# A change to a kernel

A Trainium2 kernel in raw Bass. Each change is traced through the code before it is run; then its result is given, and at the end why.

## The inputs

From the reference program:

~~~python
D_MODEL = 1024
BATCH = 1
SEQ = 256
DEPTH = 2
D_MIX = D_MODEL
HEAD_DIM = 64
RET_HEADS = 4
RET_WIDTH = RET_HEADS * HEAD_DIM
RET_CHUNK = 128
ROPE_BASE = 10000.0
NSA_HEADS = 8
NSA_KV_HEADS = 2
NSA_GROUP = NSA_HEADS // NSA_KV_HEADS
NSA_WIDTH = NSA_HEADS * HEAD_DIM
NSA_KV_WIDTH = NSA_KV_HEADS * HEAD_DIM
CMP_LEN = 32
CMP_STRIDE = 16
SEL_LEN = 64
N_SELECT = 16
WINDOW = 512
NSA_QBLOCK = 64
N_BRANCH = 3
FORCE_SCORE = 1.0e4
LRU_WIDTH = D_MIX - RET_WIDTH - NSA_WIDTH
LRU_BLOCKS = 4
LRU_BLOCK_DIM = LRU_WIDTH // LRU_BLOCKS
CONV_WIDTH = 4
LRU_C = 8.0
DEEPNORM_ALPHA = (2.0 * DEPTH) ** 0.25
DEEPNORM_BETA = (8.0 * DEPTH) ** -0.25
LN_EPS = 1e-5
IN_SIZES = (RET_WIDTH,) * 4 + (NSA_WIDTH,) + (NSA_KV_WIDTH,) * 6 + (NSA_WIDTH, NSA_HEADS * N_BRANCH, LRU_WIDTH, LRU_WIDTH)
D_IN = sum(IN_SIZES)
IN_SPLIT_POINTS = tuple(int(v) for v in np.cumsum(IN_SIZES)[:-1])
N_MIXERS = 2
DSW_GROUPS = ((128, 1), (512, 4), (2048, 16))
DSW_N_GROUPS = len(DSW_GROUPS)
def setup_inputs(seed=0):
    out = dict(first_inputs(seed))
    for name, value in second_inputs(seed + 1).items():
        if name != "x":
            out[name + "_2"] = value
    return out
def setup_inputs(seed=0):
    import zlib
    import numpy as np
    out = dict(_drawn_inputs(seed))
    spreads = {}
    factors = {'nsa_cmp_pos': 4.6,
     'lru_conv_b': 4.727,
     'lru_b_a': 8.0,
     'lru_b_x': 8.0,
     'norm_mix_2': 6.167,
     'norm_ffn_2': 3.516,
     'a_q_gain_2': 8.0,
     'a_k_gain_2': 8.0,
     'b_q_gain_2': 8.0,
     'b_k_gain_2': 8.0}
    for name, (base, spread) in spreads.items():
        noise = np.random.default_rng([zlib.crc32(name.encode()), seed]).standard_normal(out[name].shape)
        drawn = base * np.exp(spread * noise) if base else spread * noise
        out[name] = __import__('jax').numpy.asarray(drawn.astype(out[name].dtype))
    for name, factor in factors.items():
        out[name] = (out[name] * factor).astype(out[name].dtype)
    return out
~~~

## The kernel

This version passes the check below. Parts that the changes do not touch are left out, as marked.

~~~python
import math
from contextlib import ExitStack
import numpy as np
import concourse.bass as bass
from concourse import mybir
S = 256
TT = S // 128
D = 1024
KD = D // 128
HD = 64
LAYERS = 2
D_IN = 3352
D_FF = 4096
RET_HEADS, NSA_HEADS, NSA_GROUPS, DSW_GROUPS, DSW_HEADS, MOBA_HEADS = 4, 8, 2, 3, 8, 16
# ... lines 15 to 17 left out
COL = dict(rq=0, rk=256, rv=512, rg=768, nq=1024, nkc=1536, nvc=1664, nks=1792, nvs=1920,
           nkw=2048, nvw=2176, ng=2304, ngl=2816, lx=2840, lg=3096)
# ... lines 20 to 24 left out
    half = HD // 2
# ... lines 26 to 55 left out
def build(nc, dram, out):
    F = mybir.dt.float32
    FR = mybir.dt.float32r
# ... lines 59 to 63 left out
    FIRST = {}
    def add_blocks(name, w, row0, rows, col_list, form, use):
        FIRST.setdefault(name, len(BLOCKS))
        for c0, n in col_list:
            BLOCKS.append(dict(w=w, row0=row0, kts=rows // 128, c0=c0, n=n, form=form, use=use,
                               first=True, last=True, act0=0, name=name))
    IN_COLS = [(COL["nq"], 512), (COL["nkc"], 512)]
    for l in range(LAYERS):
# ... lines 72 to 80 stand in the diff
        FIRST[f"down{l}"] = len(BLOCKS)
        for c in range(2):
            for k in range(4):
                BLOCKS.append(dict(w=dram["ffn_w2_2"][l], row0=k * D, kts=8, c0=512 * c, n=512, form="tok",
                                   use="residual", first=k == 0, last=k == 3, act0=8 * k, name=f"down{l}"))
# ... lines 86 to 111 left out
    def freed(b, half):
        before = sum(d["last"] for d in BLOCKS[:b])
        return before - bank(b, half) + half + 1 if paired(b) else before + 1
    def used(c):
        return sum(j < BLOCKS[b]["kts"] // 4 - 1 for b, j in CHUNKS[:c + 1])
    ACTS = [8, 8, 8, 8, 8, 0, 8, 8, 0, 8]
    X0, Y0, X1, Y1, DSW_U, DSW_Y, FFN0_U, MOBA_U, MOBA_Y, FFN1_U = range(10)
    LRU_CHUNK = [0, 1, 0, 1, 0, 0, 0, 0, 0, 0]
    ACT0 = [sum(ACTS[:i]) // 2 for i in range(11)]
    TRANS0 = [sum(1 if c else n // 2 for n, c in zip(ACTS[:i], LRU_CHUNK)) for i in range(10)]
    UNIT0 = [0, 16, 32, 40]
    PCH0 = [0, 16, 32, 56]
    STG0 = [0, 8, None, 16]
# ... lines 125 to 137 left out
    with ctx:
        def sb(name, shape, dt=F):
            return ctx.enter_context(nc.sbuf_tensor(name, shape, dt))
        def sem(name):
            return ctx.enter_context(nc.semaphore(name))
        x = sb("x_res", [128, TT, D])
        y = sb("y_tok", [128, TT, D])
        act_hi = sb("act_hi", [128, KD, S], FR)
        act_lo = sb("act_lo", [128, KD, S], FR)
# ... lines 147 to 149 left out
        ident = sb("ident", [128, 128])
# ... lines 151 to 161 left out
        conv_w = sb("conv_w", [128, LAYERS, 2, 4])
        lru_v = sb("lru_v", [128, LAYERS, 4, 2])
        lru_hb = sb("lru_hb", [128, LAYERS, 2, 2])
        lru_sp = sb("lru_sp", [128, LAYERS * 2])
        lam_exp = sb("lam_exp", [128, LAYERS * 2])
# ... lines 167 to 180 left out
        with nc.sbuf_tensor("area", [128, AREA], F) as area:
            pass
        hid = ctx.enter_context(nc.sbuf_tensor("hid", [128, 2, 32, S], FR))
# ... lines 184 to 186 left out
        def cut(at, n, pattern=None, **sizes):
            v = area[:, at:at + n]
            return v.rearrange(pattern, **sizes) if pattern else v
        proj = cut(0, TT * 2840, "p (t n) -> p t n", t=TT)
        R = TT * 2840
# ... lines 192 to 194 left out
        ret_T = cut(R + 1536, 1024, "p (c n) -> p c n", c=4)
        lru_w = cut(R + 2560, 2048, "p (k c n) -> p k c n", k=4, c=2)
# ... lines 197 to 210 left out
        BLK, CW, LRU_T = R - 4864, R - 3840, R - 1792
        v_bd = cut(BLK, 512, "p (h n) -> p h n", h=8)
        k_bd = cut(BLK + 512, 64, "p (g e n) -> p g e n", g=2, e=2)
        k_c2 = cut(BLK + 576, 128, "p (c n) -> p c n", c=2)
# ... lines 215 to 225 stand in the diff
        dil_P = cut(10240, 4608, "p (s n) -> p s n", s=4)
        dil_PT = cut(14848, 2304, "p (s n) -> p s n", s=6)
        block_st = cut(14848, 256, "p (s n) -> p s n", s=8)
# ... lines 229 to 233 left out
        ps = [ctx.enter_context(nc.psum_tensor(f"ps{i}", [128, 512], F)) for i in (0, 1)]
        ps_mid = ctx.enter_context(nc.psum_tensor("ps_mid", [128, 2560], F))
        ps23, ps4, ps5, ps6 = ps_mid[:, 0:1024], ps_mid[:, 1024:1536], ps_mid[:, 1536:2048], ps_mid[:, 2048:2560]
# ... lines 237 to 243 stand in the diff
        w_hi_done = sem("w_hi_done")
        w_lo_done = sem("w_lo_done")
        w_used = sem("w_used")
        acc_ready = sem("acc_ready")
        acc_free = [sem("acc_free0"), sem("acc_free1")]
# ... lines 249 to 257 left out
        y_ready = sem("y_ready")
# ... lines 259 to 261 left out
        at_ps = sem("at_ps")
        at_hi = sem("at_hi")
        at_lo = sem("at_lo")
# ... lines 265 to 272 left out
        stg_ps = sem("stg_ps")
        stg_a = sem("stg_a")
# ... lines 275 to 278 left out
        ro_ps = sem("ro_ps")
        rv_centred = sem("rv_centred")
        ro_squares = sem("ro_squares")
        tanh_done = sem("tanh_done")
# ... lines 283 to 296 left out
        ttr_done = sem("ttr_done")
# ... lines 298 to 302 left out
        t_ready = sem("t_ready")
# ... lines 304 to 309 stand in the diff
        ret_done = sem("ret_done")
# ... lines 311 to 322 left out
        x_new = sem("x_new")
        out_done = sem("out_done")
        lam_abs = sem("lam_abs")
        lam_e = sem("lam_e")
        dve_step = sem("dve_step")
        small_in = sem("small_in")
        lru_in = sem("lru_in")
# ... lines 330 to 344 left out
        def nsa_gate(i):
            return proj[:, i, COL["ng"]:COL["ng"] + 512]
# ... lines 347 to 363 left out
        last_block = {}
        for b, d in enumerate(BLOCKS):
            last_block[d["name"]] = b
        def blocks(name):
            return range(FIRST[name], last_block[name] + 1)
# ... lines 369 to 376 stand in the diff
            n = len(stage_plan(ph, p))
            return STG0[ph] + n * p + n
# ... lines 379 to 387 left out
        def operands(a, i):
# ... lines 389 to 394 stand in the diff
            return act_hi, p, act_lo, p
        block = ctx.enter_context(nc.Block())
        @block.sync
        def _(sp):
            for c, (b, j) in enumerate(CHUNKS):
# ... lines 400 to 403 left out
                for c0, at, n in pieces(b):
                    src = d["w"][r0:r0 + 512, c0:c0 + n].rearrange("(k p) n -> p k n", p=128)
# ... lines 406 to 415 left out
        def _(pool):
            def compression_operands(l):
                if l:
                    pool.wait_ge(y_ready, 2 * l)
                    pool.wait_ge(lru_y, l)
# ... lines 421 to 431 stand in the diff
                b = FIRST[f"in{l}"] + 1
                for half in range(2):
                    pool.wait_ge(acc_free[half], free_count(b) + 1)
                pool.wait_ge(relb_one, 1)
                for v in range(2):
                    c0 = COL[("nkc", "nvc")[v]]
                    for e in range(2):
                        ins = pool.tensor_copy(k_dup[:, v, :, :, 64 * e:64 * e + 64],
# ... lines 440 to 450 stand in the diff
                                e = n % 2
                                pool.dma_start(gate_w[64 * e:64 * e + 64, m, i, n // 2, 64 * e:64 * e + 64],
                                               dram[nm][m, n]).then_inc(gate_in, 16)
            pool.dma_start(ident[:, :], dram["c_ident"]).then_inc(ident_in, 16)
# ... lines 455 to 458 left out
            with nc.allow_non_contiguous_dma(reason="vectors of one element per partition"):
# ... lines 460 to 473 left out
                for l in range(LAYERS):
# ... lines 475 to 478 left out
                    for i, nm in enumerate(("ln_g", "ln_b")):
                        pool.dma_start(ln_v[:, i, :], dram[nm][l].partition_broadcast(128)).then_inc(ln_in, 16)
                        pool.dma_start(ln_f[:, i, :], dram[nm][l].rearrange("(c p) -> p c", p=128)).then_inc(ln_in, 16)
                for u in range(DSW_HEADS + MOBA_HEADS):
                    g = UNIT0[2] + u
                    if u < 4:
# ... lines 485 to 490 stand in the diff
                    else:
                        pool.wait_ge(ttr_done, g - 4 + 1)
                    if u < DSW_HEADS:
                        src = bass.AP(bias_vec.tensor, u * 384, [[1, 128], [16 * 384, 3], [1, S]])
                        dst = bias_of(u).rearrange("p (g n) -> p g n", g=3)
                    else:
                        src = bass.AP(bias_vec.tensor, (3 * 16 + u - DSW_HEADS) * 384, [[1, 128], [1, S]])
# ... lines 498 to 501 left out
        def _(pe):
# ... lines 503 to 513 left out
            def token_steps(b, half, ks):
# ... lines 515 to 519 left out
                for k in ks:
# ... lines 521 to 530 left out
                    if hidden:
                        ah = h_hi[:, d["act0"] + k, 128 * half:128 * half + 128]
                        al = h_lo[:, d["act0"] + k, 128 * half:128 * half + 128]
                    elif d["name"] == "mobao" and k < 4:
# ... lines 535 to 540 stand in the diff
                    wh, wl = w_hi[:, c % RING, k % 4, 0:n], w_lo[:, c % RING, k % 4, 0:n]
                    pe.matmul(o, ah, wh, start=first, stop=False)
                    pe.matmul(o, ah, wl, start=False, stop=False)
# ... lines 544 to 604 left out
            def gemms(name, count=None, halfway=None, after={}):
                for i, b in enumerate(blocks(name)[:count]):
                    if paired(b):
                        if i == 0:
                            pair(b, lambda: normalized_acts((name == "dsw") * 1, 1), (0, 1), 4)
                        continue
                    for j in range(2):
                        part(b, j, halfway=halfway if i == j == 0 else None)
                        if (i, j) in after:
                            after[i, j]()
                    if b == BIAS_BLOCK:
                        bias_vectors()
# ... lines 617 to 641 left out
            def transpose_acts(a, src, kts, chunks=None):
                for i in range(kts // 2) if chunks is None else chunks:
                    if a == X0 and i % 2 == 0:
                        pe.wait_ge(x_in[i // 2], 16)
                    for q in range(4):
                        k, t = 2 * i + q // 2, q % 2
                        mm = pe.transpose(bank_of(a, i)[:, 128 * q:128 * q + 128],
                                          src[:, t, 128 * k:128 * k + 128], ident[:, :])
# ... lines 650 to 659 stand in the diff
                pe.wait_ge(lru_th, l + 1)
                for c in range(2):
                    for q in range(4):
                        p, t = q // 2, q % 2
                        mm = pe.transpose((ps7, ps5)[c][:, 128 * q:128 * q + 128],
                                          rot[:, t, 256 * c + 128 * p:256 * c + 128 * p + 128], ident[:, :])
                    mm.then_inc(stg_ps, 1)
            def retention_scores(l, heads):
# ... lines 668 to 678 left out
            def retention_output(l):
                pe.wait_ge(rs_sb, RET_HEADS * l + RET_HEADS)
                pe.wait_ge(rv_centred, l + 1)
                for h in range(RET_HEADS):
                    v = lambda t: proj[:, t, COL["rv"] + 64 * h:COL["rv"] + 64 * h + 64]
                    o1 = ps7[:, 128 * h + 64:128 * h + 128]
                    pe.matmul(o1, ret_P[:, h, 128:256], v(0), start=True, stop=False)
                    pe.matmul(o1, ret_P[:, h, 256:384], v(1), start=False, stop=True)
                    mm = pe.matmul(ps7[:, 128 * h:128 * h + 64], ret_P[:, h, 0:128], v(0), start=True, stop=True)
                mm.then_inc(ro_ps, 1)
# ... lines 689 to 706 left out
            def nsa_weight_transposes(l, u):
# ... lines 708 to 710 left out
                for i, at in enumerate((S, 0, 128)):
                    mm = pe.transpose(ps4[:, 128 * i:128 * i + 128], nsa_weights(u)[:, at:at + 128], ident[:, :])
# ... lines 713 to 720 stand in the diff
                c0 = COL[("nvs", "nvw")[br]] + 64 * (c // 2)
# ... lines 722 to 808 left out
                def ahead(count):
                    for _ in range(count):
                        next(rest)
# ... lines 812 to 881 left out
                def ahead(count):
                    for _ in range(count):
                        next(rest)
# ... lines 885 to 953 left out
            def compressed_transposes(l):
                pe.wait_ge(cmp_weighted, l + 1)
                for t in range(TT):
                    mm = pe.transpose(ps7[:, 128 * t:128 * t + 128], cmp_L[:, 128 * t:128 * t + 128], ident[:, :])
                mm.then_inc(cmp_t, 1)
            def compressed_output(l, i):
                pe.wait_ge(cmp_pt, l + 1)
                for c in (2 * i, 2 * i + 1):
                    for e in range(2):
                        mm = pe.matmul(ps6[64 * e:64 * e + 64, S * (c % 2):S * (c % 2) + S], v_bd[:, 2 * c + e, :],
                                       cmp_PT, start=False, stop=i == 0 and c == 1)
                if i == 0:
                    mm.then_inc(o_ready, 1)
            def lru_gates(l):
                pe.wait_ge(gate_in, 16 * 8 * LAYERS)
                pe.wait_ge(lru_xc, 2 * l + 2)
                pe.wait_ge(cmp_pt, l + 1)
                for i in range(2):
                    for c in range(2):
                        mm = pe.matmul((ps7, ps5)[i][:, S * c:S * c + S], gate_w[:, l, i, c, :], lru_w[:, 0, c, :], start=True, stop=True)
                mm.then_inc(lru_z, 1)
            def hybrid(l):
# ... lines 976 to 987 left out
                rest = dense()
                def ahead(count):
                    for _ in range(count):
                        next(rest)
                ahead(4)
                nsa_transposes(l, (5,), 3)
                nsa_pair_scores(l, 0)
# ... lines 995 to 1004 stand in the diff
                    if u in small:
                        small[u]()
                    ahead(AHEAD_B[u])
                    if u % 2:
                        nsa_output(l, u // 2)
                        if u // 2 + 2 < 8:
# ... lines 1011 to 1019 stand in the diff
# ... lines 1020 to 1034 left out
        def _(act):
# ... lines 1036 to 1050 left out
            def take(b, half):
# ... lines 1052 to 1059 left out
                if d["use"] == "proj":
                    dst = proj if d["name"].startswith("in") else qkv
                    act.activation(dst[:, half, d["c0"]:d["c0"] + n], ps[at][:, 0:n], ACT.Copy,
                                   scale=1.0 if dst is proj else rstd[:, 0, half:half + 1]).then_inc(acc_free[at], 1)
                if d["use"] == "window":
                    act.activation(proj[:, half, d["c0"]:d["c0"] + 256], ps[at][:, 0:256], ACT.Copy)
                    act.activation(gate_c[:, half, :], ps[at][:, 256:280], ACT.Tanh, scale=0.5).then_inc(acc_free[at], 1)
                if d["use"] == "gate":
                    act.activation(nsa_gate(half), ps[at][:, :], ACT.Tanh, scale=0.5).then_inc(tanh_done, 1)
                if d["use"] == "qk":
# ... lines 1070 to 1076 stand in the diff
                if d["use"] == "lru":
                    act.activation(lru_T[:, 2 * half:2 * half + 2, :].rearrange("p c n -> p (c n)"), ps[at][:, :], ACT.Copy).then_inc(acc_free[at], 1)
# ... lines 1079 to 1115 left out
            def splits(b, half):
                for c in split_after(b, half):
                    split_hi(c)
            def gemms(name, count=None, begin=None, also={}):
                for i, b in enumerate(blocks(name)[:count]):
                    if paired(b):
                        if i == 0:
                            after_pair(b, begin)
                        continue
                    for half in range(2):
                        after_half(b, half, also.get((i, half)))
                    if b == BIAS_BLOCK:
                        bias_vectors()
# ... lines 1129 to 1285 left out
            def block_attention():
# ... lines 1287 to 1297 left out
                units(3, MOBA_HEADS, {0: lambda: splits(f + 3, 0), 1: lambda: splits(f + 3, 1), 2: lambda: splits(f + 4, 0), 3: lambda: take(f + 4, 0), 4: lambda: splits(f + 4, 1), 6: lambda: splits(f + 5, 0), 8: lambda: take(f + 5, 0), 9: lambda: splits(f + 5, 1)},
                      front={1: lambda: take(f + 3, 1), 4: lambda: take(f + 4, 1), 9: lambda: take(f + 5, 1)})
                pair_high(7)
            def nsa_transposed(l, c):
                act.wait_ge(stg_ps, STG0[l] + c + 1)
# ... lines 1303 to 1310 stand in the diff
                nsa_transposed(l, 0)
# ... lines 1312 to 1316 left out
                units(l, 16, start="both")
# ... lines 1318 to 1324 stand in the diff
                    take(b + 1, 1)
                def hook4():
                    act.wait_ge(cmp_l, l + 1)
                    act.activation(cmp_L, cmp_L, ACT.Exp).then_inc(cmp_p, 1)
                    take(b + 2, 0)
                def hook5():
                    take(b + 2, 1)
                def hook6():
# ... lines 1333 to 1377 stand in the diff
                act.wait_ge(lru_z, l + 1)
                for i in range(2):
                    for c in range(2):
                        act.activation(lru_w[:, 1 + i, c, :], (ps7, ps5)[i][:, S * c:S * c + S], ACT.Tanh,
                                       bias=lru_hb[:, l, i, c:c + 1], scale=0.5)
                act.activation(lru_gate_out, lru_T[:, 2:4, :], ACT.Tanh, scale=0.5).then_inc(lru_th, 1)
            def lru_decay(l):
# ... lines 1385 to 1387 left out
                act.activation(lru_w[:, 3, :, :].rearrange("p c n -> p (c n)"), nla, ACT.Tanh).then_inc(lru_at, 1)
            def lru_root(l):
                act.wait_ge(lru_v2, l + 1)
                v2 = lru_w[:, 3, :, :].rearrange("p c n -> p (c n)")
# ... lines 1392 to 1399 stand in the diff
                        act.wait_ge(acc_free[half], free_count(FIRST[("", "up0", "moba", "up1")[i]]))
                for t in range(TT):
                    if i == 0:
                        act.wait_ge(x_new, TT * (LAYERS - 1) + t + 1)
# ... lines 1404 to 1434 left out
        def _(dve):
# ... lines 1436 to 1475 left out
            def take(b, half):
# ... lines 1477 to 1481 left out
                if d["use"] in ("deepnorm", "residual"):
                    dve.wait_ge(acc_ready, ready(b, half))
                    r = x[:, half, d["c0"]:d["c0"] + n]
                    if d["use"] == "deepnorm":
                        dve.scalar_tensor_tensor(out=r, in0=r, scalar=ALPHA, in1=ps[at][:, 0:n],
                                                 op0=ALU.mult, op1=ALU.add).then_inc(acc_free[at], 1)
                    else:
                        w = rstd[:, 1, half:half + 1] if d["name"].startswith("down") else 1.0
# ... lines 1490 to 1496 stand in the diff
                    key = b - 1 in (FIRST["moba"], FIRST["moba"] + 3)
                    for t in range(TT):
                        dve.wait_ge(acc_free[bank(b, t)], freed(b, t))
# ... lines 1500 to 1569 left out
            def splits(b, half):
                for c in split_after(b, half):
                    split_lo(c)
# ... lines 1573 to 1585 left out
            def gain_products():
                dve.wait_ge(small_in, SMALL)
# ... lines 1588 to 1593 stand in the diff
                dve.scalar_tensor_tensor(out=le, in0=lam, scalar=-1.0, in1=lam, op0=ALU.mult, op1=ALU.max).then_inc(lam_abs, 1)
                dve.wait_ge(lam_e, 1)
# ... lines 1596 to 1637 left out
            def units(ph, n, hooks={}, start=None):
# ... lines 1639 to 1709 left out
                for u in range(n):
# ... lines 1711 to 1718 stand in the diff
                    if ph == 3 and u % 2 and u + 2 < n:
# ... lines 1720 to 1723 left out
                    if ph == 3 and u in BLOCK_STAGED:
# ... lines 1725 to 1735 stand in the diff
            def dilated():
# ... lines 1737 to 1811 left out
                def hook1():
                    splits(f + 3, 0)
                    take(f + 3, 1)
# ... lines 1815 to 1823 left out
            def decay_scores(l, h):
                dve.wait_ge(rs_ps, RET_HEADS * l + h + 1)
                o = (ps7, ps5)[h % 2]
                dve.tensor_tensor(ret_P[:, h, 0:S], o[:, 0:S], decay[:, h, :], ALU.mult)
                dve.tensor_tensor(ret_P[:, h, S:384], o[:, S:384], decay[:, h, 0:128], ALU.mult).then_inc(rs_sb, 1)
# ... lines 1829 to 1831 left out
            ret_o = ps7.rearrange("p (h d) -> p h d", d=HD)
            cen = tmp_tok[:, 0:512].rearrange("p (h d) -> p h d", d=HD)
# ... lines 1834 to 1840 stand in the diff
                dve.tensor_tensor(rv, rv, spread(st[:, 1, 0:1], [(4, 2), (1, 4), (0, HD)]), ALU.subtract).then_inc(rv_centred, 1)
            def retention_norm(l):
# ... lines 1843 to 1849 stand in the diff
                                  spread(proj[:, 0, COL["rg"]:COL["rg"] + 1], [(HD, 4), (2840, 2), (1, HD)]), ALU.mult).then_inc(ret_done, 1)
            def nsa_transposed(l, chunks):
                for c in chunks:
                    dve.wait_ge(stg_ps, STG0[l] + c + 1)
# ... lines 1854 to 1870 left out
            def compressed_rows(l):
                dve.wait_ge(cmp_raw, l + 1)
                dve.tensor_copy(k_c2[0:32], spread(ps7[0:32, 0:1], [(0, 2), (1, HD)]))
                dve.tensor_copy(v_c[0:32], ps7[0:32, 64:128]).then_inc(cmp_tok, 1)
# ... lines 1875 to 1888 left out
            def compressed_weights(l):
# ... lines 1890 to 1895 left out
                                       spread(gate_c[:, 0, 0:1], [(24, 2), (3, 8)]), ALU.mult))
# ... lines 1897 to 1903 stand in the diff
                dve.wait_ge(consts_in, 16 * 8)
                nsa_transposed(l, (1, 3))
                for half in range(2):
                    dve.wait_ge(acc_free[half], free_count(b + 1))
                done(dve.tensor_scalar(gate_c[:, :, :], gate_c[:, :, :], 1.0, 0.25, ALU.add, ALU.mult))
                splits(b, 1)
                nsa_transposed(l, (5,))
# ... lines 1911 to 1975 stand in the diff
                done(dve.tensor_scalar(xc[:, c, :], xv, w[:, 3:4], lru_v[:, l, 0, c:c + 1], ALU.mult, ALU.add))
# ... lines 1977 to 1982 left out
            def lru_gate(l):
                dve.wait_ge(lru_th, l + 1)
                xc, th_r, ti = flat_lru[0], lru_w[:, 1], flat_lru[2]
                dve.scalar_tensor_tensor(out=ti, in0=ti, scalar=1.0, in1=xc, op0=ALU.add, op1=ALU.mult)
                for c in range(2):
                    ins = dve.tensor_scalar(th_r[:, c, :], th_r[:, c, :], 1.0, lru_sp[:, 2 * l + c:2 * l + c + 1], ALU.add, ALU.mult)
                ins.then_inc(lru_nla, 1)
                done(dve.scalar_tensor_tensor(out=lru_gate_out, in0=lru_gate_out, scalar=1.0, in1=lru_T[:, 2:4, :], op0=ALU.add, op1=ALU.mult))
            def lru_square(l):
                a, rf, tf = flat_lru[0], flat_lru[1], flat_lru[3]
                dve.wait_ge(lru_at, l + 1)
                done(dve.tensor_tensor(rf, a, a, ALU.mult))
                dve.scalar_tensor_tensor(out=tf, in0=rf, scalar=1.0, in1=tf, op0=ALU.add, op1=ALU.mult).then_inc(lru_v2, 1)
# ... lines 1996 to 2002 left out
                    dve.scalar_tensor_tensor(out=res, in0=res, scalar=0.5, in1=lru_gate_out, op0=ALU.mult, op1=ALU.mult).then_inc(lru_y, 1)
# ... lines 2004 to 2011 stand in the diff
                dve.wait_ge(acc_free[c], freed(b, t))
# ... lines 2013 to 2045 left out
            def scale_residual(l):
                dve.wait_ge(at_ps, TRANS0[(X1, DSW_U)[l]] + 4)
                for t in range(TT):
                    done(dve.tensor_tensor(x[:, t, :], x[:, t, :], ln_v[:, 0, :], ALU.mult))
                    dve.tensor_tensor(x[:, t, :], x[:, t, :], ln_v[:, 1, :], ALU.add).then_inc(x_new, 1)
# ... lines 2051 to 2077 left out
    arrays, dram = {}, {}
# ... lines 2079 to 2081 left out
        dram[name] = nc.dram_tensor(f"in_{name}", a.shape, mybir.dt.from_np(a.dtype), kind="ExternalInput").ap()
# ... lines 2083 to 2086 left out
~~~

## The check

Each version is built for the chip and then run in the instruction-level simulator with its race detector on. The run must end, and the outputs must be finite and agree with the reference within bounds. A version can fail by a data race, a semaphore race, a deadlock, NaN or inf, wrong values, a read of memory that it has not written, or a refusal by the build. The simulator fills memory that was never written with NaN and refuses most reads of bytes that still belong to an earlier tile. The race detector takes semaphore waits and drains, with what follows from them, as order. Queue order serves between TensorE's matmuls and transposes, except in the row-tile case below; on another engine it does not order a compute instruction's write after an earlier compute instruction's read, whatever the distance. It also counts as data races, when nothing orders them, two engines on one PSUM bank and 32-partition quadrant, reads included; two matmuls from different row tiles of one tiling mode into one bank and quadrant; and two Pool instructions in which different Q7 cores both read or both write the same 16 partitions, the cores being counted from each operand's start partition. A wait on an engine's compute instruction covers its earlier compute instructions. Most reads of SBUF or PSUM bytes last written under another tensor's name are refused, padding included.

## Change 1, to the kernel above

~~~diff
--- before.py
+++ after.py
@@ -72,9 +72,9 @@
         w = dram["w_in"][l]
         add_blocks(f"in{l}", w, 0, D, IN_COLS, "tok", "proj")
         add_blocks(f"in{l}", w, 0, D, [(COL["nkw"], 280)], "tok", "window")
-        add_blocks(f"in{l}", w, 0, D, [(COL["ng"], 512)], "feat", "gate")
         add_blocks(f"in{l}", w, 0, D, [(COL["lx"], 512)], "feat", "lru")
         add_blocks(f"in{l}", w, 0, D, [(COL["rq"], 512), (COL["rv"], 512)], "tok", "proj")
+        add_blocks(f"in{l}", w, 0, D, [(COL["ng"], 512)], "feat", "gate")
         add_blocks(f"out{l}", dram["w_out"][l], 0, D, [(0, 512), (512, 512)], "tok", "deepnorm")
     def add_ffn(l):
         add_blocks(f"up{l}", dram["ffn_w1_2"][l], 0, D, [(512 * i, 512) for i in range(8)], "feat", "relu2")
@@ -215,11 +215,16 @@
         v_c = cut(BLK + 704, 64)
         cmp_L = cut(BLK + 768, 256)
         tmp_tok = cut(CW, 1024)
+        held = cut(CW + 1024, 512)
         cmp_PT = cut(CW + 1536, 256)
         cmp_pos = cut(LRU_T, 32, "p (v m) -> p v m", v=2)
-        ln_v = cut(10240, 2048, "p (v n) -> p v n", v=2)
-        ln_f = cut(12288, 16, "p (v k) -> p v k", v=2)
-        ln_fs = cut(12304, 16, "p (v k) -> p v k", v=2)
+        ln_v = cut(LRU_T, 2048, "p (v n) -> p v n", v=2)
+        ln_f = cut(LRU_T + 2048, 16, "p (v k) -> p v k", v=2)
+        ln_fs = cut(LRU_T + 2064, 16, "p (v k) -> p v k", v=2)
+        hid_flat = hid.rearrange("p a c n -> p (a c n)")
+        LRU_W, K_C = LRU_T - 8192, LRU_T - 5120
+        lru_parts = [hid_flat[:, LRU_W + 512 * i:LRU_W + 512 * i + 512] for i in (2, 3)]
+        ret_parts = [hid_flat[:, K_C + 512 * i:K_C + 512 * i + 512] for i in range(2)]
         qkv = cut(0, 9216, "p (t n) -> p t n", t=TT)
         sq = [cut(at, 1024, "p (t n) -> p t n", t=TT) for at in (9216, 13312, 14336, 15616, 10240, 11264, 3072)]
         stage = cut(10240, 3072, "p (s c n) -> p s c n", s=2, c=6)
@@ -237,7 +242,6 @@
         ps7 = ctx.enter_context(nc.psum_tensor("ps7", [128, 512], F))
         pair_bank = [ps6, ps7]
         nsa_bank = [ps4, ps5, ps23[:, 0:512], ps23[:, 512:1024], ps6, ps7]
-        ret_bank = ps23[:, 512:1024]
         act_bank = [ps4, ps5, ps23[:, 0:512], ps23[:, 512:1024]]
         bias_vec = nc.dram_tensor("bias_vec", [4, 16, 384], F, kind="Internal").ap()
         w_arrived = [sem(f"w_arrived{i}") for i in range(RAW)]
@@ -304,6 +308,7 @@
         pt_a = sem("pt_a")
         pt_d = sem("pt_d")
         o_ready = sem("o_ready")
+        held_done = sem("held_done")
         lru_x = sem("lru_x")
         lru_xc = sem("lru_xc")
         lru_z = sem("lru_z")
@@ -369,8 +374,8 @@
         def free_count(b):
             return sum(d["last"] for d in BLOCKS[:b])
         BIAS_BLOCK = 0
-        Y_TILES = [1, 0, 2]
-        Y_ORDER = [6, 7, 2, 3, 0, 1, 4, 5]
+        Y_TILES = [3, 0, 1, 2]
+        Y_ORDER = [6, 7, 0, 1, 2, 3, 4, 5]
         def tiles(b, half):
             return Y_ORDER if BLOCKS[b]["use"] == "deepnorm" and half == 0 else list(range(BLOCKS[b]["kts"]))
         def stage_count(ph, p, i):
@@ -389,6 +394,12 @@
             if i < 2 and a in (FFN0_U, FFN1_U):
                 return early_acts[:, 0, 2 * i:2 * i + 2, :], early_acts[:, 1, 2 * i:2 * i + 2, :]
             return act_hi[:, 2 * i:2 * i + 2, :], act_lo[:, 2 * i:2 * i + 2, :]
+        def mixed_operand(k, half):
+            parts = lru_parts if k >= 6 else ret_parts if k < 2 else None
+            if parts is None:
+                return act_hi[:, k, 128 * half:128 * half + 128], act_lo[:, k, 128 * half:128 * half + 128]
+            at = S * (k % 2) + 128 * half
+            return parts[0][:, at:at + 128], parts[1][:, at:at + 128]
         def block_operand(p):
             if p < 4:
                 return ((h_hi, 30, h_lo, 0), (h_hi, 31, h_lo, 1), (h_lo, 2, h_hi, 16), (h_lo, 3, h_hi, 17))[p]
@@ -421,11 +432,18 @@
                     pool.wait_ge(ret_done, l)
                 for v in range(2):
                     pool.dma_start(cw[:, v], dram["nsa_cmp_w"][l, v].rearrange("(m q) e -> q m e", q=128)).then_inc(cw_in, 16)
+                if l:
+                    pool.wait_ge(x_new, TT * l)
                 for v in range(2):
                     for e in range(2):
                         pool.dma_start(cmp_pos[64 * e:64 * e + 64, v, :],
                                        dram["nsa_cmp_pos"][l, v].rearrange("(m e) d -> e d m", e=2)[e]).then_inc(cw_in, 16)
                 if l == 0:
+                    for m in range(LAYERS):
+                        for c in range(2):
+                            pool.dma_start(conv_w[:, m, c], dram["lru_conv_w"][m, :, 128 * c:128 * c + 128].rearrange("k p -> p k")).then_inc(lru_in, 16)
+                        for i, nm in enumerate(("lru_conv_b", "lru_b_a", "lru_b_x", "lru_lambda")):
+                            pool.dma_start(lru_v[:, m, i], dram[nm][m].rearrange("(c p) -> p c", p=128)).then_inc(lru_in, 16)
                     pool.wait_ge(vec_sb, 1)
                     pool.dma_start(bias_vec[0:3, 0:8].rearrange("k h m -> h k m"), vec[0:8, 0:3, :]).then_inc(vec_out, 16)
                     pool.dma_start(bias_vec[3, 0:16], vec[0:16, 3, :]).then_inc(vec_out, 16)
@@ -440,11 +458,6 @@
                                                proj[:, :, c0:c0 + 128].rearrange("p t (g d) -> p t g d", g=2))
                 ins.then_inc(k_dup_done, 1)
                 if l == 0:
-                    for m in range(LAYERS):
-                        for c in range(2):
-                            pool.dma_start(conv_w[:, m, c], dram["lru_conv_w"][m, :, 128 * c:128 * c + 128].rearrange("k p -> p k")).then_inc(lru_in, 16)
-                        for i, nm in enumerate(("lru_conv_b", "lru_b_a", "lru_b_x", "lru_lambda")):
-                            pool.dma_start(lru_v[:, m, i], dram[nm][m].rearrange("(c p) -> p c", p=128)).then_inc(lru_in, 16)
                     for m in range(LAYERS):
                         for i, nm in enumerate(("lru_w_a", "lru_w_x")):
                             for n in range(4):
@@ -485,6 +498,7 @@
                         for half in range(2):
                             pool.wait_ge(acc_free[half], freed(FIRST["dsw"] + 4, half))
                         pool.wait_ge(vec_out, 32)
+                        pool.wait_ge(x_new, TT * LAYERS)
                     elif DSW_HEADS <= u < DSW_HEADS + 4:
                         for half in range(2):
                             pool.wait_ge(acc_free[half], free_count(FIRST["moba"]))
@@ -535,6 +549,8 @@
                         hi, at_h, lo, at_l = block_operand(k)
                         ah = hi[:, at_h, 128 * half:128 * half + 128]
                         al = lo[:, at_l, 128 * half:128 * half + 128]
+                    elif d["use"] == "deepnorm":
+                        ah, al = mixed_operand(k, half)
                     else:
                         ah = act_hi[:, k, 128 * half:128 * half + 128]
                         al = act_lo[:, k, 128 * half:128 * half + 128]
@@ -650,10 +666,9 @@
                     mm.then_inc(at_ps, 1)
             def retained_acts(l):
                 pe.wait_ge(ret_done, l + 1)
-                pe.wait_ge(ttr_done, UNIT0[l] + 16)
                 for q in range(4):
                     k, t = q // 2, q % 2
-                    mm = pe.transpose(ret_bank[:, 128 * q:128 * q + 128], y[:, t, 128 * k:128 * k + 128], ident[:, :])
+                    mm = pe.transpose(ps7[:, 128 * q:128 * q + 128], y[:, t, 128 * k:128 * k + 128], ident[:, :])
                 mm.then_inc(at_ps, 1)
             def retention_transposes(l):
                 pe.wait_ge(rot_done, l + 1)
@@ -713,8 +728,10 @@
                 mm.then_inc(t_ready, 1)
             def nsa_output(l, p):
                 c, br = p // 2, p % 2
-                if p % 4 == 0 and (l or p):
-                    pe.wait_ge(y_ready, 2 * l + p // 4)
+                if p == 0 and l:
+                    pe.wait_ge(y_ready, 2 * l)
+                if p == 4:
+                    pe.wait_ge(held_done, l + 1)
                 nsa_emptied(l, 2 * p)
                 nsa_emptied(l, 2 * p + 1)
                 o = ps6[:, S * (c % 2):S * (c % 2) + S]
@@ -995,10 +1012,10 @@
                 ahead(3)
                 nsa_pair_scores(l, 1)
                 ahead(3)
-                small = {7: lambda: lru_gates(l), 11: lambda: retention_transposes(l), 12: lambda: retention_scores(l, (0, 1))}
+                small = {7: lambda: lru_gates(l), 10: lambda: retention_scores(l, (0, 1)), 15: lambda: retained_acts(l)}
                 late = {0: lambda: compress(l), 1: lambda: compressed_operands(l), 2: lambda: compressed_scores(l),
-                        5: lambda: compressed_transposes(l), 7: lambda: compressed_output(l, 0), 12: lambda: retention_scores(l, (2, 3)),
-                        13: lambda: compressed_output(l, 1), 14: lambda: retention_output(l)}
+                        5: lambda: compressed_transposes(l), 7: lambda: compressed_output(l, 0), 8: lambda: retention_transposes(l),
+                        10: lambda: retention_scores(l, (2, 3)), 11: lambda: compressed_output(l, 1), 12: lambda: retention_output(l)}
                 for u in range(16):
                     ahead(AHEAD_A[u])
                     nsa_weight_transposes(l, u)
@@ -1011,9 +1028,8 @@
                             nsa_pair_scores(l, u // 2 + 2)
                     if u in late:
                         late[u]()
-                ahead(4)
-                retained_acts(l)
-                ahead(2)
+                for _ in rest:
+                    pass
                 for k in (Y_ORDER[4:6], Y_ORDER[6:8]):
                     for i in range(2):
                         tokens(o + i, 0, k)
@@ -1070,7 +1086,7 @@
                     i, squares = qk_block(b)
                     if i >= 8:
                         act.wait_ge(qk_norm, i - 1)
-                    elif i == 4:
+                    elif i == 3:
                         act.wait_ge(x_new, TT * LAYERS)
                     act.activation(qkv[:, half, d["c0"]:d["c0"] + n], ps[at][:, :], ACT.Copy)
                     act.activation(squares[:, half, :], ps[at][:, :], ACT.Square).then_inc(acc_free[at], 1)
@@ -1303,8 +1319,11 @@
                 at, k = ((0, 2), None, (4, 2), None, (8, 2))[c]
                 act.activation(nT[:, at:at + k, :].rearrange("p c n -> p (c n)"), nsa_bank[c][:, 0:S * k], ACT.Copy,
                                scale=HD ** -0.5 if c == 0 else 1.0).then_inc(stg_a, 1)
+            def lru_exponentials():
+                act.wait_ge(lam_abs, 1)
+                act.activation(lam_exp[:, :], lam_exp[:, :], ACT.Exp, scale=-1.0).then_inc(lam_e, 1)
             def hybrid(l):
-                gemms(f"in{l}", 2)
+                gemms(f"in{l}", 2, also={} if l else {(1, 1): lru_exponentials})
                 b = FIRST[f"in{l}"] + 2
                 splits(b, 0)
                 act.wait_ge(vec_out, 32)
@@ -1318,7 +1337,7 @@
                 units(l, 16, start="second pair")
                 def retention_gate():
                     for half in range(2):
-                        act.wait_ge(acc_free[half], free_count(b + 5))
+                        act.wait_ge(acc_free[half], free_count(b + 4))
                     act.activation(y[:, :, 0:256], proj[:, :, COL["rg"]:COL["rg"] + 256], ACT.Tanh, scale=0.5).then_inc(tanh_done, 1)
                 def hook1():
                     take(b + 1, 0)
@@ -1333,45 +1352,44 @@
                     act.wait_ge(cmp_t, l + 1)
                     act.activation(cmp_PT, ps7[:, 0:256], ACT.Copy).then_inc(cmp_pt, 1)
                     splits(b + 2, 1)
-                    if l == 0:
-                        act.wait_ge(lam_abs, 1)
-                        act.activation(lam_exp[:, :], lam_exp[:, :], ACT.Exp, scale=-1.0).then_inc(lam_e, 1)
                 def hook7():
                     lru_gates(l)
+                def front8():
+                    act.wait_ge(o_ready, 2 * l + 1)
+                    act.activation(held, ps6[:, :], ACT.Copy).then_inc(held_done, 1)
                 def hook8():
                     take(b + 3, 0)
                     splits(b + 3, 0)
                 def hook9():
+                    act.wait_ge(stg_ps, STG0[l] + 7)
+                    act.activation(ret_T[:, 0:2, :].rearrange("p c n -> p (c n)"), ps7[:, :], ACT.Copy).then_inc(stg_a, 1)
                     lru_decay(l)
                     take(b + 3, 1)
                 def hook11():
-                    act.wait_ge(stg_ps, STG0[l] + 7)
-                    act.activation(ret_T[:, 0:2, :].rearrange("p c n -> p (c n)"), ps7[:, :], ACT.Copy).then_inc(stg_a, 1)
+                    retention_gate()
                     lru_root(l)
-                def hook12():
+                def hook13():
                     take(b + 4, 0)
-                    splits(b + 4, 0)
-                def hook13():
-                    take(b + 4, 1)
+                    act.wait_ge(ro_ps, l + 1)
+                    act.activation(ret_squares, ps7[:, :], ACT.Square).then_inc(ro_squares, 1)
                 def hook14():
                     lru_operand(l)
-                    mixed_hi(l, 1)
+                    take(b + 4, 1)
                     splits(b + 4, 1)
-                    retention_gate()
-                    act.wait_ge(ro_ps, l + 1)
-                    act.activation(ret_squares, ps7[:, :], ACT.Square).then_inc(ro_squares, 1)
                 units(l, 16, {0: lambda: splits(b + 1, 0), 1: hook1, 2: lambda: splits(b + 1, 1), 3: lambda: splits(b + 2, 0), 4: hook4, 5: hook5,
                               6: hook6, 7: hook7, 8: hook8, 9: hook9, 10: lambda: splits(b + 3, 1), 11: hook11,
-                              12: hook12, 13: hook13, 14: hook14})
+                              12: lambda: splits(b + 4, 0), 13: hook13, 14: hook14}, front={8: front8})
                 mixed_hi(l, 0)
+                mixed_hi(l, 1)
                 mixed_hi(l, 2)
             def mixed_hi(l, i):
-                if i:
+                if i == 0:
+                    act.wait_ge(at_ps, TRANS0[(Y0, Y1)[l]] + 1)
+                    act.activation(ret_parts[0], ps7[:, :], ACT.Copy).then_inc(at_hi, 1)
+                else:
                     act.wait_ge(y_ready, 2 * l + i)
-                else:
-                    act.wait_ge(at_ps, TRANS0[(Y0, Y1)[l]] + 1)
-                src = nsa_gate(i - 1) if i else ret_bank
-                act.activation(act_hi[:, 2 * i:2 * i + 2, :].rearrange("p k n -> p (k n)"), src, ACT.Copy).then_inc(at_hi, 1)
+                    act.wait_ge(acc_ready, 2 * last_block[f"in{l}"] + 2)
+                    act.activation(act_hi[:, 2 * i:2 * i + 2, :].rearrange("p k n -> p (k n)"), nsa_gate(i - 1), ACT.Copy).then_inc(at_hi, 1)
             ret_squares = tmp_tok[:, 512:1024]
             lru_gate_out = y[:, :, 768:1024]
             def lru_gates(l):
@@ -1392,8 +1410,7 @@
                 act.activation(v2, v2, ACT.Sqrt).then_inc(lru_m, 1)
             def lru_operand(l):
                 act.wait_ge(lru_y, l + 1)
-                act.wait_ge(acc_ready, 2 * last_block[f"in{l}"] + 2)
-                act.activation(act_hi[:, 6:8, :].rearrange("p c n -> p (c n)"), lru_w[:, 1, :, :].rearrange("p c n -> p (c n)"), ACT.Copy).then_inc(at_hi, 1)
+                act.activation(lru_parts[0], lru_w[:, 1, :, :].rearrange("p c n -> p (c n)"), ACT.Copy).then_inc(at_hi, 1)
             def square_sums(i):
                 if i:
                     for half in range(2):
@@ -1490,7 +1507,7 @@
                         dve.scalar_tensor_tensor(out=r, in0=ps[at][:, 0:n], scalar=w, in1=r,
                                                  op0=ALU.mult, op1=ALU.add).then_inc(acc_free[at], 1)
                 if d["use"] == "gate":
-                    dve.wait_ge(tanh_done, 3 * int(d["name"][-1]) + half + 1)
+                    dve.wait_ge(tanh_done, 3 * int(d["name"][-1]) + half + 2)
                     dve.scalar_tensor_tensor(out=nsa_gate(half), in0=nsa_gate(half), scalar=1.0, in1=ps[at][:, :],
                                              op0=ALU.add, op1=ALU.mult).then_inc(acc_free[at], 1)
                 if d["name"] == "moba" and d["use"] == "qk" and half == 1:
@@ -1588,6 +1605,7 @@
                 done(dve.tensor_tensor(qk_gain[:, :], qk_g[:, 0:4:2], qk_g[:, 1:4:2], ALU.mult))
                 done(dve.tensor_scalar(qk_gain[:, :], qk_gain[:, :], HD ** -0.5, None, ALU.mult))
             def lru_params():
+                dve.wait_ge(lru_in, 16 * 6 * LAYERS)
                 done(dve.tensor_scalar(lru_hb[:, :, :, :], lru_v[:, :, 1:3, :], 0.5, None, ALU.mult))
                 lam = lru_v[:, :, 3, :]
                 le = lam_exp[:, :].rearrange("p (l c) -> p l c", l=LAYERS)
@@ -1711,8 +1729,6 @@
                     if ph == 3 and u and u % 2 == 0:
                         pair_low(u // 2 - 1)
                     transposed(u)
-                    if ph < 2 and u == 8:
-                        gated_output(ph, 0)
                     if u % 2 == 0 and u + 3 < n and (u or ph == 3):
                         logits(u + 2)
                         logits(u + 3)
@@ -1725,11 +1741,13 @@
                         staged(BLOCK_STAGED[u])
                     if u in hooks:
                         hooks[u]()
-                if ph < 2:
-                    gated_output(ph, 1)
             def gated_output(l, i):
-                dve.wait_ge(o_ready, 2 * l + i + 1)
-                dve.tensor_tensor(nsa_gate(i), ps6, nsa_gate(i), ALU.mult).then_inc(y_ready, 1)
+                dve.wait_ge(acc_free[i], freed(FIRST[f"in{l}"] + 6, i))
+                if i:
+                    dve.wait_ge(o_ready, 2 * l + 2)
+                else:
+                    dve.wait_ge(held_done, l + 1)
+                dve.tensor_tensor(nsa_gate(i), ps6 if i else held, nsa_gate(i), ALU.mult).then_inc(y_ready, 1)
             def dil_low(p):
                 dve.wait_ge(pair_hi, p + 1)
                 dve.tensor_tensor(act_lo[:, p, :], ps7[:, S * (p % 2):S * (p % 2) + S], act_hi[:, p, :].bitcast(F), ALU.subtract).then_inc(pair_lo, 1)
@@ -1834,7 +1852,7 @@
             squ = tmp_tok[:, 512:1024].rearrange("p (h d) -> p h d", d=HD)
             def centred_values(l):
                 for half in range(2):
-                    dve.wait_ge(acc_free[half], free_count(FIRST[f"out{l}"]))
+                    dve.wait_ge(acc_free[half], free_count(FIRST[f"in{l}"] + 6))
                 rv = proj[:, :, COL["rv"]:COL["rv"] + 256].rearrange("p t (h d) -> p t h d", d=HD)
                 done(dve.tensor_reduce(out=spread(st[:, 0, 0:1], [(4, 2), (1, 4)]), in_=rv, axis=AX, op=ALU.add))
                 done(dve.tensor_scalar(st[:, 1, 0:8], st[:, 0, 0:8], 1.0 / HD, None, ALU.mult))
@@ -1843,7 +1861,7 @@
                 dve.wait_ge(ro_squares, l + 1)
                 done(dve.tensor_reduce(out=st[:, 5, 0:8], in_=squ, axis=AX, op=ALU.add))
                 rsqrt(st[:, 5, 0:8], 4.0 / HD, 4.0e-5, st[:, 6, 0:8])
-                dve.wait_ge(tanh_done, 3 * l + 3)
+                dve.wait_ge(tanh_done, 3 * l + 1)
                 done(gate_silu(l, 0, 256, COL["rg"]))
                 done(dve.tensor_tensor(cen, ret_o, spread(st[:, 6, 0:1], [(1, 8), (0, HD)]), ALU.mult))
                 dve.tensor_tensor(spread(y[:, 0, 0:1], [(HD, 4), (D, 2), (1, HD)]), cen.rearrange("p (h t) d -> p h t d", t=2),
@@ -1897,7 +1915,7 @@
                 done(dve.tensor_tensor(co, co, spread(cmp_any[:, 0:1], [(1, 2), (0, 8)]), ALU.mult))
                 dve.tensor_tensor(rows, rows, spread(cmp_w[:, 0:1], [(1, 16), (0, 16)]), ALU.mult).then_inc(cmp_weighted, 1)
             def hybrid(l):
-                gemms(f"in{l}", 2, begin=(lambda: scale_residual(0)) if l else None)
+                gemms(f"in{l}", 2, begin=(lambda: scale_residual(0)) if l else None, also={} if l else {(1, 1): lru_params})
                 b = FIRST[f"in{l}"] + 2
                 splits(b, 0)
                 dve.wait_ge(vec_out, 32)
@@ -1911,65 +1929,65 @@
                 units(l, 16, start="both")
                 compression_rows(l)
                 units(l, 16, start="second pair")
-                def hook1():
-                    compressed_rows(l)
-                    take(b + 1, 0)
                 def hook2():
-                    take(b + 1, 1)
                     compressed_operands(l)
                     splits(b + 1, 1)
                 def hook3():
                     compressed_logits(l)
+                    lru_conv(l, 0)
                 def hook5():
                     compressed_weights(l)
-                    if l == 0:
-                        dve.wait_ge(lru_in, 16 * 6 * LAYERS)
-                    lru_conv(l, 0)
+                    lru_conv(l, 1)
                 def hook6():
-                    lru_conv(l, 1)
-                    if l == 0:
-                        lru_params()
-                def hook10():
                     for half in range(2):
-                        dve.wait_ge(acc_free[half], free_count(b + 4))
+                        dve.wait_ge(acc_free[half], free_count(b + 3))
                     rotate()
-                    lru_square(l)
-                def hook11():
+                def hook9():
                     dve.wait_ge(stg_ps, STG0[l] + 8)
                     dve.tensor_copy(ret_T[:, 2:4, :].rearrange("p c n -> p (c n)"), ps5[:, :]).then_inc(stg_d, 1)
-                    splits(b + 3, 1)
-                def hook12():
+                    splits(b + 3, 0)
+                def hook10():
+                    lru_square(l)
                     decay_scores(l, 0)
                     decay_scores(l, 1)
+                def hook11():
+                    splits(b + 3, 1)
+                    decay_scores(l, 2)
+                    decay_scores(l, 3)
+                    centred_values(l)
+                def hook12():
                     lru_scan(l, 0)
                     lru_scan(l, 1)
                 def hook13():
-                    decay_scores(l, 2)
-                    decay_scores(l, 3)
                     splits(b + 4, 0)
-                    centred_values(l)
+                    retention_norm(l)
                 def hook14():
+                    take(b + 4, 0)
                     lru_operand(l)
-                    mixed_lo(l, 1)
-                    splits(b + 4, 1)
-                    retention_norm(l)
-                units(l, 16, {0: lambda: splits(b + 1, 0), 1: hook1, 2: hook2, 3: hook3, 4: lambda: splits(b + 2, 0),
-                              5: hook5, 6: hook6, 7: lambda: splits(b + 2, 1), 8: lambda: lru_gate(l), 9: lambda: splits(b + 3, 0),
+                    gated_output(l, 0)
+                units(l, 16, {0: lambda: splits(b + 1, 0), 1: lambda: compressed_rows(l), 2: hook2, 3: hook3, 4: lambda: splits(b + 2, 0),
+                              5: hook5, 6: hook6, 7: lambda: splits(b + 2, 1), 8: lambda: lru_gate(l), 9: hook9,
                               10: hook10, 11: hook11, 12: hook12, 13: hook13, 14: hook14})
                 mixed_lo(l, 0)
+                mixed_lo(l, 1)
+                take(b + 4, 1)
+                gated_output(l, 1)
+                mixed_lo(l, 2)
+                splits(b + 4, 1)
                 if l == 0:
                     gain_products()
-                mixed_lo(l, 2)
             def mixed_lo(l, i):
                 a = (Y0, Y1)[l]
-                dve.wait_ge(at_hi, ACT0[a] + LRU_CHUNK[a] + Y_TILES.index(i) + 1)
-                src = nsa_gate(i - 1) if i else ret_bank
-                dve.tensor_tensor(act_lo[:, 2 * i:2 * i + 2, :].rearrange("p k n -> p (k n)"), src,
-                                  act_hi[:, 2 * i:2 * i + 2, :].rearrange("p k n -> p (k n)").bitcast(F), ALU.subtract).then_inc(at_lo, 1)
+                dve.wait_ge(at_hi, ACT0[a] + Y_TILES.index(i) + 1)
+                if i == 0:
+                    dve.tensor_tensor(ret_parts[1], ps7[:, :], ret_parts[0].bitcast(F), ALU.subtract).then_inc(at_lo, 1)
+                else:
+                    dve.tensor_tensor(act_lo[:, 2 * i:2 * i + 2, :].rearrange("p k n -> p (k n)"), nsa_gate(i - 1),
+                                      act_hi[:, 2 * i:2 * i + 2, :].rearrange("p k n -> p (k n)").bitcast(F), ALU.subtract).then_inc(at_lo, 1)
             lru_gate_out = y[:, :, 768:1024]
             flat_lru = [lru_w[:, i].rearrange("p c n -> p (c n)") for i in range(4)]
             def lru_conv(l, c):
-                dve.wait_ge(acc_free[0], free_count(FIRST[f"in{l}"] + 4) + 1)
+                dve.wait_ge(acc_free[0], free_count(FIRST[f"in{l}"] + 3) + 1)
                 xc = lru_w[:, 0]
                 w = conv_w[:, l, c]
                 xv = lru_T[:, c, :]
@@ -2004,8 +2022,7 @@
             def lru_operand(l):
                 dve.wait_ge(at_hi, ACT0[2 * l + 1] + 1)
                 dve.wait_ge(lru_y, l + 1)
-                dve.tensor_tensor(act_lo[:, 6:8, :].rearrange("p c n -> p (c n)"), flat_lru[1],
-                                  act_hi[:, 6:8, :].rearrange("p c n -> p (c n)").bitcast(F), ALU.subtract).then_inc(at_lo, 1)
+                dve.tensor_tensor(lru_parts[1], flat_lru[1], lru_parts[0].bitcast(F), ALU.subtract).then_inc(at_lo, 1)
             def deepnorm(l, t, c):
                 b = FIRST[f"out{l}"] + c
                 take(b, t)
~~~

### Trace

1. The diff, in order.
- `ng` becomes in-block +6; lru is +3, rq +4, rv +5.
- New `held` (CW+1024..1536). `ln_v`, `ln_f`, `ln_fs` move to LRU_T. `lru_parts` and `ret_parts` are views of `hid`.
- `ret_bank` is removed and semaphore `held_done` is added.
- `Y_TILES` and `Y_ORDER` are reordered, and `mixed_operand` is added.
- Pool: a wait on x_new before `cmp_pos`, earlier lru loads, and an x_new wait before the bias loads.
- PE: `retained_acts` into ps7 at u=15, `nsa_output` waits, earlier retention steps, and one drain of `rest`.
- ACT: the qk wait moves to i==3; lru exponentials, hooks, `front8` and `mixed_hi` change.
- DVE: tanh counts, hooks, `gated_output`, `mixed_lo`, `lru_conv` and `lru_operand` change.

2. tanh_done. ACT raises it in `retention_gate` (hook 11), then in take(b+4,0) (hook 13), then in take(b+4,1) (hook 14), giving 3l+1, 3l+2 and 3l+3. `retention_norm` waits 3l+1 and the gate take waits 3l+half+2, so 3l+2 and 3l+3. The counts match.

3. at_hi. The layer's ACT order is lru_operand, mixed_hi 0, 1, 2, giving ACT0+1 to ACT0+4. ACTS 8 gives four chunks. DVE waits ACT0+1 for lru, then `Y_TILES.index(i) + 1` with [3,0,1,2], giving +2, +3, +4. DVE's at_lo increments come in the same order. The PE wait by tile is left out; Y_ORDER [6,7,0,1,2,3,4,5] agrees with this order.

4. Block counts. `rotate` needs rq (b+2). It waits free_count(b+3), met by ACT take(b+2,1) in hook 5. `centred_values` and `retention_gate` need rv and rg (b+3). They wait free_count(in+6), which equals free_count(b+4), met by hook 9. `lru_conv` needs half 0 of b+1: it waits free_count(in+3)+1 on acc_free[0], met in hook 1. All agree.

5. ps6 and `held`. `compressed_output(l,0)` raises o_ready at u=7. ACT's front8 waits 2l+1 and copies ps6. PE waits held_done l+1 at p==4 (u=9), before the first write of the second half, and p 0..3 lie before o_ready. `compressed_output(l,1)` moves to u=11, which is after that wait. In layer 1, p==0 waits y_ready 2, raised after DVE read ps6. The Trainium skill treats two engines on one bank and quadrant as a collision, and here every change of hands has a wait.

6. Could `held` hit cw? Compression weights are 2 x 1024 elements and plausibly start at CW. PE reads them at late 0, before the o_ready matmul that ACT awaits. The layer 1 load waits y_ready 2l, which follows DVE's read of `held`. ret_squares and cen end at tmp_tok 1024. This closes.

7. ps7 and ps5, in PE order. cmp transposes come at 5, and ACT reads them for cmp_pt. lru_gates at 7 waits cmp_pt. Retention transposes at 8 wait lru_th and rot_done, and rotate is in DVE hook 6. ACT copies ps7 and DVE copies ps5 in hook 9. Scores come at 10, the second pair at late 10, and decay reads in hooks 10 and 11. The score waits themselves are left out; their counts (stg, rs_sb) are unchanged by the move. Output at 12 waits rs_sb and rv_centred. ACT squares in hook 13 and DVE norm follows in hook 13. `retained_acts` at 15 waits ret_done, which follows both ps7 readers. mixed_hi(0) reads after at_ps, and mixed_lo(0) after at_hi +2, so the two never overlap.

8. Do these hooks wait in a circle? DVE hook 9 needs stg_ps +8, issued by PE at late 8. DVE hook 10 needs lru_at (ACT hook 9) and rs_ps 1 and 2. PE late 10 needs DVE hook 10, whose own needs are already issued. DVE hook 11 needs rs_ps 3 and 4 from late 10. ACT hook 11 `lru_root` needs lru_v2 from DVE hook 10, and DVE hook 12 needs lru_m. ACT hook 13 needs ro_ps from PE late 12, which needs rv_centred from DVE hook 11. DVE hook 13 needs ro_squares. ACT hook 14 needs lru_y from DVE hook 12. There is no circle.

9. Tail. DVE take(b+4,0) is in hook 14, and take(b+4,1) follows all units, mixed_lo(0) and mixed_lo(1). mixed_lo(1) needs ACT mixed_hi(1): y_ready 2l+1 (hook 14) and acc_ready of the last in-block, which ACT already met in hook 14. mixed_lo(0) needs `retained_acts`, issued before PE's last output. gated_output(1) needs o_ready 2l+2, and PE reaches that at u=15. mixed_hi(2) then runs.

10. Could PE stall inside the loop on bank 1 or on the low weights of splits(b+4,1), both now served after DVE's unit 15? If the dense generator put a second out block before t_ready 15, that would hang. The earlier code left six steps after the loop, so at most few out steps come inside it. The generator and AHEAD tables are left out, and no printed line puts such a step there.

11. `ln_v` at LRU_T. It overlaps cmp_pos, and Pool now waits x_new TT*l before layer 1's cmp_pos, after both scale_residual adds. ACT's layer 1 lru take comes units later. For DSW, the qk wait moves to the i==3 square (15616..16640) and the bias loads gain x_new, so moved bytes and moved waits match. The load's own waits and AREA are left out.

12. lru_T now lands in hook 1, over cmp_pos. PE's compress is at late 0, before the transposes of u=1 that hook 1's unit follows. DVE's compression rows come before the second pair. This is ordered.

13. Names. `lru_parts` slots 2 and 3 and `ret_parts` are written and read as `hid`. Slots 2 and 3 are last used by the scan, before lru_y, which ACT waits for; the result is read from slot 1. In layer 1, tanh writes these bytes as `area` before they are read. The K_C bytes are presumably compression operands, dead after late 0.

14. lru parameters. Twelve DMAs of 16 make 192, equal to 16*6*2. DVE raises lam_abs, ACT answers at its own (1,1), and DVE waits lam_e. DVE's gemms header is left out, so whether it takes `also` is not visible.

15. Weighing. Every printed count and bank hand-over closes. The riskiest new access is PE's reuse of ps6 at p==4 beside ACT's copy into `held`, closed by `pe.wait_ge(held_done, l + 1)`. The remaining doubt is a hang through the late take(b+4,1), or an overlap hidden in unseen layouts. The forecast is a pass.

Verdict before the run: it passes the check (chance of passing: 66 in 100).

### Result

The version passed the check.

## Why change 1 passed

A near version failed with a data race:

~~~text
RaceCondition: Single-core race (core 0)
READ(area) without proper synchronization with prior op WRITE(area) which is DVE instruction #216, but this READ is only synchronized with DVE instructions through #214.
Prior Instruction I-7986 : DVE TensorScalarPtr wait:S[tanh_done]>=2 out=[dt.float32@area_set+2304:[[19008, 128], [1, 512]]] in=[dt.float32@area_set+2304:[[19008, 128], [1, 512]], 1, dt.float32@ps0_set:[[512, 128], [1, 512]]] op0=AluOpType.add reverse0=False op1=AluOpType.mult reverse1=False apply_transpose=False is_tensor_scalar_addr=False is_scalar_tensor_tensor=True is_tensor_tensor_scan=False negate_second_output=False  update:S[acc_free0]++1
[cut]
~~~

From that version to this one:

~~~diff
--- before.py
+++ after.py
@@ -1743,4 +1743,5 @@
                         hooks[u]()
             def gated_output(l, i):
+                dve.wait_ge(acc_free[i], freed(FIRST[f"in{l}"] + 6, i))
                 if i:
                     dve.wait_ge(o_ready, 2 * l + 2)
@@ -1963,6 +1964,6 @@
                 def hook14():
                     take(b + 4, 0)
+                    lru_operand(l)
                     gated_output(l, 0)
-                    lru_operand(l)
                 units(l, 16, {0: lambda: splits(b + 1, 0), 1: lambda: compressed_rows(l), 2: hook2, 3: hook3, 4: lambda: splits(b + 2, 0),
                               5: hook5, 6: hook6, 7: lambda: splits(b + 2, 1), 8: lambda: lru_gate(l), 9: hook9,
~~~

The easiest place to break is `gated_output`. The gate block is now the last in-block (+6), so DVE's `take` writes `nsa_gate(i)` shortly before `gated_output` reads it on the same engine. `dve.wait_ge(acc_free[i], freed(FIRST[f"in{l}"] + 6, i))` keeps it right. The take ends in `.then_inc(acc_free[at], 1)`, and, if the block is unpaired (`paired` is not printed), `freed` is `before + 1`, 7 in layer 0.

The near version lacked that wait. Its message names write #216: `wait:S[tanh_done]>=2`, `area` offset 2304 (`COL["ng"]`), `update:S[acc_free0]++1`. That is the half-0 gate take of layer 0 (3·0+0+2 = 2). The READ was synchronized with DVE only through #214. The reader is not named; very likely it is `gated_output(0, 0)`. `held_done` comes from ACT and does not cover this take. The same diff also moved `lru_operand(l)` ahead; its separate effect is not run.

The check's rule decides this: waits and drains give order, DVE queue order alone does not. The Trainium skill's VectorE page agrees that the per-op DRAIN does not make a same-engine read-after-write safe. Before the change, the gate take lay well before the call at `u == 8`, with waits between.

On a chip. No chip run of this version is shown, and a pass in the simulator leaves that open.

The trace in hindsight. No step decided the real risk: steps 5 to 9 closed cross-engine hand-overs, but DVE's write of `nsa_gate(i)` followed by its own read was never asked about, nor was the new `acc_free` wait listed in step 1. Step 15 claims more than the trace had checked: "Every printed count and bank hand-over closes", yet `freed(in+6, i)`, 7 if unpaired, was never counted; the pass shows that it closes, not that it had been traced. Its riskiest access, ps6 with `held_done`, was not the one that broke the near version. Steps 6 ("plausibly"), 10, 11, 13 ("presumably") and 14 rested on left-out lines; 8 and 9 assumed PE and ACT waits not printed. In the simulator the pass settles the doubts about a hang, layout overlap and the `also` argument.

To carry over. When a change moves a VectorE write close to a VectorE read of the same bytes, look for a wait on a semaphore that the writing instruction or a later VectorE compute instruction raises, or for an explicit drain, and check the wait's count; waits on other engines' results do not cover it unless those follow from that write.
